# A change to a kernel

A Trainium2 kernel in Tile. Each change is traced through the code before it is run; then its result is given, and at the end why.

## The inputs

From the reference program:

~~~python
D_MODEL = 1024
BATCH = 1
SEQ = 256
DEPTH = 2
N_MIXERS = 2
N_ML_LAYERS = (DEPTH + 1) // 2
N_NSA_LAYERS = DEPTH // 2
RMS_EPS = 1e-6
LN_EPS = 1e-6
NEG_INF = -1e30
ML_INNER = 2 * D_MODEL
ML_HEADS = 4
ML_DH = ML_INNER // ML_HEADS
ML_CONV = 4
ML_QKV_BLK = 4
ML_NBLK = ML_INNER // ML_QKV_BLK
ML_CHUNK = 64
NSA_HEADS = 16
NSA_GROUPS = 4
NSA_HPG = NSA_HEADS // NSA_GROUPS
NSA_DK = 64
NSA_DV = 64
NSA_INNER = NSA_HEADS * NSA_DV
NSA_PROJ = NSA_HEADS * NSA_DK + 6 * NSA_GROUPS * NSA_DK + NSA_INNER + 3 * NSA_HEADS
ROPE_DIM = NSA_DK // 4
ROPE_THETA = 500000.0
CMP_BLOCK = 32
CMP_STRIDE = 16
CMP_HIDDEN = 2 * NSA_DK
SEL_BLOCK = 64
SEL_TOPK = 16
SEL_LOCAL = 2
SEL_FORCE = 1e9
SEL_Q_BLOCK = 16
WINDOW = 512
WIN_Q_BLOCK = 128
kernel_name = 'mlstm_nsa_interleaved_hybrid'
_drawn_inputs = setup_inputs
def setup_inputs(seed: int = 0) -> dict:
    key = jax.random.key(seed)
    ks = jax.random.split(key, 24)
    f32 = jnp.float32
    def nrm(k, shape, fan):
        return jax.random.normal(k, shape, f32) * fan ** -0.5
    def gain(k, shape):
        return 1.0 + 0.02 * jax.random.normal(k, shape, f32)
    def small(k, shape, s=0.02):
        return s * jax.random.normal(k, shape, f32)
    LM, LN = N_ML_LAYERS, N_NSA_LAYERS
    b_if = jnp.concatenate([small(ks[10], (LM, ML_HEADS), 0.1),
                            jnp.linspace(3.0, 6.0, ML_HEADS, dtype=f32)[None, :]
                            + small(ks[11], (LM, ML_HEADS), 0.01)], axis=-1)
    return {
        'x': jax.random.normal(ks[0], (BATCH, SEQ, D_MODEL), f32),
        'ml_norm': gain(ks[1], (LM, D_MODEL)),
        'ml_w_in': nrm(ks[2], (LM, D_MODEL, 2 * ML_INNER), D_MODEL),
        'ml_conv_w': nrm(ks[3], (LM, ML_CONV, ML_INNER), ML_CONV),
        'ml_conv_b': small(ks[4], (LM, ML_INNER)),
        'ml_w_q': nrm(ks[5], (LM, ML_NBLK, ML_QKV_BLK, ML_QKV_BLK), ML_QKV_BLK),
        'ml_w_k': nrm(ks[6], (LM, ML_NBLK, ML_QKV_BLK, ML_QKV_BLK), ML_QKV_BLK),
        'ml_w_v': nrm(ks[7], (LM, ML_NBLK, ML_QKV_BLK, ML_QKV_BLK), ML_QKV_BLK),
        'ml_w_if': nrm(ks[8], (LM, 3 * ML_INNER, 2 * ML_HEADS), 3 * ML_INNER),
        'ml_b_if': b_if,
        'ml_ln_w': gain(ks[12], (LM, ML_INNER)),
        'ml_skip': gain(ks[13], (LM, ML_INNER)),
        'ml_w_out': nrm(ks[14], (LM, ML_INNER, D_MODEL), ML_INNER),
        'nsa_norm': gain(ks[15], (LN, D_MODEL)),
        'nsa_w_in': nrm(ks[16], (LN, D_MODEL, NSA_PROJ), D_MODEL),
        'nsa_b_gate': small(ks[17], (LN, 3 * NSA_HEADS)),
        'nsa_cmp_pe': small(ks[18], (LN, 2, CMP_BLOCK, NSA_DK), 0.1),
        'nsa_cmp_w1': nrm(ks[19], (LN, 2, CMP_BLOCK * NSA_DK, CMP_HIDDEN), CMP_BLOCK * NSA_DK),
        'nsa_cmp_w2': nrm(ks[20], (LN, 2, CMP_HIDDEN, NSA_DK), CMP_HIDDEN),
        'nsa_w_out': nrm(ks[21], (LN, NSA_INNER, D_MODEL), NSA_INNER),
        'final_norm': gain(ks[22], (D_MODEL,)),
    }
def setup_inputs(seed=0):
    import zlib
    import numpy as np
    out = dict(_drawn_inputs(seed))
    spreads = {}
    factors = {'ml_conv_b': 3.558,
     'ml_ln_w': 5.882,
     'ml_skip': 8.0,
     'nsa_norm': 8.0,
     'nsa_b_gate': 22.888,
     'nsa_cmp_pe': 4.072,
     'final_norm': 8.0}
    for name, (base, spread) in spreads.items():
        noise = np.random.default_rng([zlib.crc32(name.encode()), seed]).standard_normal(out[name].shape)
        drawn = base * np.exp(spread * noise) if base else spread * noise
        out[name] = __import__('jax').numpy.asarray(drawn.astype(out[name].dtype))
    for name, factor in factors.items():
        out[name] = (out[name] * factor).astype(out[name].dtype)
    return out
~~~

## The kernel

This version passes the check below. Parts that the changes do not touch are left out, as marked.

~~~python
from contextlib import ExitStack
import numpy as np
import concourse.bass as bass
import concourse.tile as tile
from concourse import mybir
from concourse._compat import with_exitstack
F32 = mybir.dt.float32
F32R = mybir.dt.float32r
AF = mybir.ActivationFunctionType
OP = mybir.AluOpType
AX = mybir.AxisListType
PSUM = bass.MemoryType.PSUM
P = 128
S = 256
D = 1024
KT = D // P
NH = 4
DH = 512
H2 = 16
G = 4
NEG = -1e30
F4 = 8
M2 = 5
VA = 2
SC = 7
YM = (1,)
LOOK = 2
PSB = {"ps": 2, "pt": 2, "px": 2, "acc0": 1, "acc1": 1}
WH = 5
WR = 4
PB = 5
PV = 4
ORDER = ("c", "k", "q0", "q1", "s2", "v", "g", "d0")
MORE = 4
CG = 1
GV = ((0, 0, 0),)
NSW = 1
LAG = (0, 4)
LAGS = {1: (0, 1)}
TR = ((0, 0),)
YH = ((3, 1),)
RBA = 3
TV = (('px', 'px'), ('acc0', 'acc1'))
TC = ('px', 'px')
TK = (('acc0', 'px'),) * 3
RE = (1, 0, 1)
KE = (0, 1)
QE = (1, 1)
ZF = 1
ZT = 3
WARM = 9
N0 = 1
SQA = (2, 3)
SQP = ()
EDGES = ((1, 8), (1, 32))
XTH = 2
NOT_POOL = (0, 1, 2, 11)
BOTH = (15, 16)
BY_DMA = [(i, 1) for i in list(range(18)) + list(range(24, 48, 2)) if i not in NOT_POOL] + [(i, 0) for i in BOTH]
WI1 = range(16)
STAGES = "A0 A1 B0 A2 B1 A3 B2 B3"
_C = {}
def _cols(table, items):
    o = 0
    for name, n in items:
        table[name] = (o, o + n)
        o += n
    return o
NC_C = _cols(_C, [
    ("bm", 32), ("maskt", P), ("mask2", 2 * P),
    ("ones", 2), ("cmask", 32), ("cany", 2), ("hmask", 4), ("oh", 512),
])
_A = {}
NC_A = _cols(_A, [
    ("wqk", 128), ("wv", 64), ("wkrep", 256), ("convw", 64), ("convb", 16), ("lnw", 16),
    ("skip", 16), ("bif", 2),
])
_B = {}
NC_B = _cols(_B, [("g", 8), ("pe", 32), ("w2k", P), ("w2v", 64), ("bg", 48)])
def constants():
    c = np.zeros((P, NC_C), np.float32)
    p = np.arange(P)
    def put(name, a):
        lo, hi = _C[name]
        c[:a.shape[0], lo:hi] = a.reshape(a.shape[0], hi - lo)
    put("bm", p[:, None] // 4 == np.arange(32)[None, :])
    oh = np.zeros((64, 4, P))
    for h in range(4):
        oh[h, h] = oh[32 + h, h] = 1.0
    put("oh", oh)
    put("maskt", np.where(p[:, None] > p[None, :], NEG, 0.0))
    m = np.where(p[None, :] > p[:, None], NEG, 0.0)
    put("mask2", np.concatenate([0.0 * m, m], 1))
    put("ones", np.ones((P, 2)))
    tok = lambda a: a.reshape(2, P, -1).transpose(1, 0, 2)
    cc = np.arange(16)
    ok = (cc[None, :] * 16 + 31 <= np.arange(S)[:, None]) & (cc[None, :] < 15)
    put("cmask", tok(np.where(ok, 0.0, NEG)))
    put("cany", tok(ok.any(1, keepdims=True).astype(np.float32)))
    put("hmask", (p // 64 * 2 + p // 16 % 2)[:, None] == np.arange(4)[None, :])
    return c
def rope_rows():
    pos = np.arange(S, dtype=np.float32)
    inv = np.float32(500000.0) ** (-np.arange(0, 16, 2, dtype=np.float32) / np.float32(16))
    ang = (pos[:, None] * inv[None, :].astype(np.float32)).T
    t = np.zeros((2, 64, 2, S), np.float32)
    t[:, :, 0] = 1.0
    t[:, 0:8, 0] = t[:, 8:16, 0] = np.cos(ang)
    t[:, 0:8, 1] = -np.sin(ang)
    t[:, 8:16, 1] = np.sin(ang)
    return t.reshape(P, 2 * S)
def prep(x, ml_norm, ml_w_in, ml_conv_w, ml_conv_b, ml_w_q, ml_w_k, ml_w_v, ml_w_if, ml_b_if,
         ml_ln_w, ml_skip, ml_w_out, nsa_norm, nsa_w_in, nsa_b_gate, nsa_cmp_pe, nsa_cmp_w1,
         nsa_cmp_w2, nsa_w_out, final_norm):
    o = {}
    f = np.float32
    o["x"] = x[0]
    o["xt"] = x[0].T.reshape(KT, P, S).transpose(1, 0, 2).reshape(P, KT * S)
    o["cst"] = constants()
    a = np.zeros((P, NC_A), f)
    def put(dst, tab, name, v):
        lo, hi = tab[name]
        dst[:v.shape[0], lo:hi] = v.reshape(v.shape[0], hi - lo)
    own = lambda w: w[0].reshape(16, 32, 4, 4).transpose(1, 3, 0, 2).reshape(P, 16, 4)
    put(a, _A, "wqk", np.concatenate([own(ml_w_q), own(ml_w_k)], 2))
    put(a, _A, "wv", own(ml_w_v))
    wk = ml_w_k[0].reshape(16, 32, 16).transpose(1, 0, 2)
    put(a, _A, "wkrep", np.repeat(wk[:, None], 4, 1).reshape(P, 256))
    chan = lambda v: v.reshape(-1, P).T
    put(a, _A, "convw", ml_conv_w[0].reshape(4, 16, P).transpose(2, 0, 1))
    put(a, _A, "convb", chan(ml_conv_b[0]))
    put(a, _A, "lnw", chan(ml_ln_w[0]))
    put(a, _A, "skip", chan(ml_skip[0]))
    o["pk0"] = np.concatenate([np.eye(P, dtype=f), chan(ml_norm[0])], 1)
    put(a, _A, "bif", ml_b_if[0].reshape(2, 4).T)
    o["pka"] = a
    wif = np.repeat(ml_w_if[0].reshape(3, 16, 32, 1, 4, 8), 4, 3).transpose(0, 2, 3, 1, 4, 5).reshape(3, P, 16, 4, 8)
    o["wvbd"] = np.zeros((32, 4, 16, 32, 4), f)
    o["wvbd"][np.arange(32), :, :, np.arange(32), :] = own(ml_w_v).reshape(32, 4, 16, 4)
    o["wvbd"] = o["wvbd"].reshape(P, 16, P)
    o["wif"] = np.concatenate([np.stack([wif[0], wif[1]], 2).reshape(P, 1024), wif[2].reshape(P, 512)], 1)
    o["wi1"] = ml_w_in[0].reshape(KT, P, 16, 256).transpose(2, 1, 0, 3).reshape(16 * P, 2048)
    o["wo1"] = ml_w_out[0].reshape(4, 4, P, 2, 512).transpose(3, 0, 2, 1, 4).reshape(8 * P, 2048)
    w = nsa_w_in[0]
    q, kc, vc, ks, vs, kw, vw, z, gl = np.split(w, np.cumsum([1024] + [256] * 6 + [1024]).tolist(), 1)
    def units(m):
        n = m.shape[1]
        return m.reshape(2, 4, P, n).transpose(0, 2, 1, 3).reshape(2 * P, 4 * n)
    cat = lambda *t: np.concatenate(t, 1)
    o["wi2"] = units(cat(kc, vc))
    keys = np.stack([ks.reshape(D, G, 64), kw.reshape(D, G, 64)], 2).reshape(D, 512)
    o["wi2k"] = cat(keys, q).reshape(KT, P, 6, 256).transpose(2, 1, 0, 3).reshape(6 * P, 2048)
    o["rope"] = rope_rows()
    o["wi2v"] = np.concatenate([units(cat(vs, gl[:, :24])), units(cat(vw, gl[:, 24:]))], 0)
    o["wi2z"] = z.reshape(KT, P, 4, 256).transpose(2, 1, 0, 3).reshape(4 * P, 2048)
    o["wo2"] = nsa_w_out[0].reshape(2, 4, P, 2, 512).transpose(3, 0, 2, 1, 4).reshape(4 * P, 2048)
    o["cw1"] = nsa_cmp_w1[0].reshape(2, 16, P, P).transpose(2, 0, 1, 3).reshape(P, 4096)
    b = np.zeros((P, NC_B), f)
    put(b, _B, "g", chan(nsa_norm[0]))
    put(b, _B, "pe", nsa_cmp_pe[0].reshape(2, 16, P).transpose(2, 0, 1))
    put(b, _B, "w2k", cat(nsa_cmp_w2[0, 0], nsa_cmp_w2[0, 0]))
    put(b, _B, "w2v", nsa_cmp_w2[0, 1])
    put(b, _B, "bg", np.repeat(nsa_b_gate[0][None], P, 0))
    o["pkb"] = b
    o["fng"] = np.repeat(final_norm[None], P, 0)
    return {k: np.ascontiguousarray(v) for k, v in o.items()}
@with_exitstack
def trunk(ctx, tc, a, out, dbg=None):
    nc = tc.nc
    dbg = dbg or {}
    sb = ctx.enter_context(tc.tile_pool(name="sb", bufs=1))
    layer = [ExitStack()]
    pool = [layer[0].enter_context(tc.tile_pool(name="s1", bufs=1))]
    pp = ctx.enter_context(tc.tile_pool(name="pp", bufs=1, space=PSUM))
    uid = [0]
    def tile_of(pl, shape, dt=F32, tag=None, bufs=1, name=None):
        uid[0] += 1
        n = f"{name or tag}_{uid[0]}"
        return pl.tile(shape, dt, tag=tag or n, bufs=bufs, name=n)
    def T(*x, **k):
        return tile_of(pool[0], *x, **k)
    def TS(*x, **k):
        return tile_of(sb, *x, **k)
    def PS(shape=(P, 512), tag="ps", name="ps"):
        uid[0] += 1
        return pp.tile(list(shape), F32, tag=tag, bufs=PSB[tag], name=f"{name}_{uid[0]}")
    f32 = lambda t: t.bitcast(F32)
    V, A, GP, PE = nc.vector, nc.scalar, nc.gpsimd, nc.tensor
    def behind(ins, first):
        tc.add_manual_dep(ins.ins, first.ins.name, mybir.DependencyInfo(mybir.DependencyClass.NoSync, mybir.DependencyReason.DATA), reason="order")
    def split(hi, lo, src):
        A.activation(hi, src, AF.Copy)
        V.tensor_tensor(lo, src, f32(hi), op=OP.subtract)
    pk0 = TS([P, P + KT], name="pk0")
    nc.scalar.dma_start(pk0, a["pk0"])
    xt = [TS([P, 2, 512], name="x") for _ in range(2)]
    xch0 = [T([P, 4, S], tag="zt", bufs=ZT, name="xch0") for _ in range(2)]
    def load_x(i):
        k = slice(2 * i % 4, 2 * i % 4 + 2)
        nc.sync.dma_start(xch0[i // 2][:, k, :].rearrange("p k s -> p (k s)"), a["xt"][:, i * 2 * S:(i + 1) * 2 * S])
    x_cols = lambda tb, kt: xt[kt // 4][:, tb, (kt % 4) * P:(kt % 4 + 1) * P]
    n_res = _C["oh"][0]
    cst = TS([P, n_res], name="cst")
    pka = T([P, NC_A], name="pka")
    pkb = TS([P, NC_B], name="pkb")
    C = lambda n: cst[:, _C[n][0]:_C[n][1]]
    CA = lambda n: pka[:, _A[n][0]:_A[n][1]]
    CB = lambda n: pkb[:, _B[n][0]:_B[n][1]]
    ident = pk0[:, 0:P]
    gain1 = pk0[:, P:]
    def load_unit(src, row, nk, nn):
        hk = nk // 2
        halves = []
        for i in range(2):
            raw = TS([P, hk, nn], tag="wr", bufs=WR)
            hi = TS([P, hk, nn], F32R, tag="wh", bufs=WH)
            lo = TS([P, hk, nn], F32R, tag="wl", bufs=WH)
            parts = 1 if loaded else 2
            for j in range(parts):
                if not loaded:
                    load_x(2 * i + j)
                w = hk // parts
                k = slice(j * w, (j + 1) * w)
                o = i * hk + j * w
                nc.sync.dma_start(raw[:, k, :].rearrange("p k n -> p (k n)"), src[row * P:(row + 1) * P, o * nn:(o + w) * nn])
                A.activation(hi[:, k, :], raw[:, k, :], AF.Copy)
                if (len(loaded), i) in BY_DMA:
                    A.activation(lo[:, k, :], raw[:, k, :], AF.Copy, scale=-1.0)
                    GP.dma_start(out=lo[:, k, :].rearrange("p k n -> p (k n)"), in_=raw[:, k, :].rearrange("p k n -> p (k n)"), accum_op=OP.add)
                else:
                    V.tensor_tensor(lo[:, k, :], raw[:, k, :], f32(hi[:, k, :]), op=OP.subtract)
            halves.append((hi, lo))
        return halves
    plan = [(a["wi1"], i, KT, 256) for i in WI1] + [(a["wo1"], i, 4, 512) for i in range(8)]
# ... lines 235 to 243 left out
    def ahead(n):
        while len(loaded) < min(n, len(plan)):
            loaded.append(load_unit(*plan[len(loaded)]))
    def next_unit(src, row_, nn):
        i = used[0]
        used[0] += 1
        assert plan[i][0] is src and plan[i][1] == row_ and plan[i][3] == nn, (i, row_, nn)
        ahead(i + 1 + LOOK)
        return loaded[i]
# ... lines 253 to 258 left out
    for _ in range(WARM):
        PE.matmul(idle, warm, warm, start=True, stop=True)
    mhalf = TS([P, 8], name="mhalf")
    GP.memset(mhalf, -0.5)
    def rstd_of(ms, n, name):
        k = ms.shape[1]
        me = T([P, k], name=name + "me")
        V.tensor_scalar(me, ms, 1.0 / n, 1e-6, op0=OP.mult, op1=OP.add)
        r = T([P, k], name=name)
        GP.tensor_tensor(r, me, mhalf[:, 0:k], op=OP.pow)
        return r
    ahead(N0)
    def transposed(kts, src, gain):
        pss = [PS((P, 2, S), tag=("ps", "pt")[kt // 2 % 2]) for kt in kts[::2]]
        at = lambda kt: pss[(kt - kts[0]) // 2][:, kt % 2, :]
        for tb in range(2):
            for kt in kts:
                PE.transpose(at(kt)[:, tb * P:(tb + 1) * P], src(tb, kt), ident)
        scaled(kts, at, gain)
    def scaled(kts, at, gain):
        for kt in kts:
            A.activation(hh[:, kt, :], at(kt), AF.Copy, scale=gain[:, kt:kt + 1])
            V.scalar_tensor_tensor(hl[:, kt, :], at(kt), gain[:, kt:kt + 1], f32(hh[:, kt, :]),
                                   op0=OP.mult, op1=OP.subtract)
    def new_h():
        return [TS([P, KT, S], F32R, tag="hT", bufs=2) for _ in range(2)]
# ... lines 285 to 293 left out
    def squares(ss, n, tb):
        junk = T([P, 512], tag="sq", bufs=1, name="junk")
        A.activation(junk, xt[n][:, tb, :], AF.Square, accum_out=ss[:, tb, n:n + 1])
    def token_scale(ss, name):
        ms = T([P, 2], name=name + "ms")
        V.tensor_reduce(ms, ss, axis=AX.X, op=OP.add)
        return rstd_of(ms, D, name)
# ... lines 301 to 303 left out
    def token_rows(r, bank, **place):
        dg = T([P, 2, P], name="dg", **place)
        ps = PS((P, S), tag=bank)
        for tb in range(2):
            V.tensor_scalar(dg[:, tb, :], ident, r[:, tb:tb + 1], None, op0=OP.mult)
            last[0] = PE.matmul(ps[:, tb * P:(tb + 1) * P], onesq, dg[:, tb, :], start=True, stop=True)
        return ps, dg
# ... lines 311 to 313 left out
    def norm1():
        V.tensor_tensor(sq1[:, 0, :], sq1[:, 0, :], sq1[:, 1, :], op=OP.add)
        ps = PS((P, 2, 2))
        for tb in range(2):
            sums = PE.matmul(ps[:, tb, :], sq1[:, 0, tb * P:(tb + 1) * P], onesq[:, 0:2], start=True, stop=True)
        V.tensor_copy(rb1, token_rows(rstd_of(ps[:, :, 0], D, "r1"), "ps")[0])
        held[EDGES[0]] = sums
        held[EDGES[1]] = last[0]
        A.activation(rb1h, rb1, AF.Copy, scale=0.5)
    norm1()
    ahead(2)
# ... lines 325 to 327 left out
    def blockdiag(src, after):
        t = T([P, 4, P], tag="m2", bufs=M2)
        ins = V.tensor_tensor(t.rearrange("p c (n j) -> p c n j", j=4),
                        src[:, :, None, :].to_broadcast([P, 4, 32, 4]), bm, op=OP.mult)
        behind(ins, after)
        return t
    def project_channels(src, row, evac, tag="px"):
        halves = next_unit(src, row, 256)
        ps = PS((P, 2, S), tag=tag)
        lags = LAGS.get(used[0] - 1, LAG)
        def product(k, c, i):
            hi, lo = halves[k // 4]
            w = (lo if i == 2 else hi)[:, k % 4, c * P:(c + 1) * P]
            m = PE.matmul(ps[:, c, :], w, (hl if i == 1 else hh)[:, k, :], start=(k, c, i) == (0, 0, 0),
                          stop=(k, i) == (KT - 1, 2), skip_group_check=True)
            if (used[0] - 1, done_[0]) in held:
                behind(m, held[used[0] - 1, done_[0]])
            done_[0] += 1
# ... lines 346 to 352 left out
    SG, PG = S + 8, P + 8
# ... lines 354 to 364 left out
            def evac_x(ps, x_=xin[:, 2 * u:2 * u + 2, 3:]):
                scaled_x[h] = V.tensor_tensor(x_, ps, spread(rb1), op=OP.mult)
# ... lines 367 to 376 left out
    def small_weights():
        bdvs = folded["bdv"] = T([P, 16, PG], name="bdv")
        wifs = [T([P, 16, n // 128, 8], tag="zt", bufs=ZT, name="wif") for n in (1024, 512)]
        V.tensor_copy(cst[:, 0:1], sq1[:, 0, 0:1])
        nc.sync.dma_start(cst, a["cst"][:, 0:n_res])
        for t, o_, n in list(zip(wifs, (0, 1024), (1024, 512)))[::-1]:
            V.tensor_copy(t[:, 0, 0, 0:1], sq1[:, 0, 0:1])
            nc.sync.dma_start(t.rearrange("p a b c -> p (a b c)"), a["wif"][:, o_:o_ + n])
        for c, dep in ((slice(0, 4), sq1[:, 0, 0:1]), (slice(4, 16), rb1[:, 0:1])):
            V.tensor_copy(bdvs[:, c.start, 0:1], dep)
            nc.sync.dma_start(bdvs[:, c, 0:P], a["wvbd"][:, c, :])
        folded["wif"] = wifs
    def fold():
# ... lines 390 to 395 left out
        AT = T([P, 16, 4], name="AT")
        V.tensor_reduce(AT, atmp.rearrange("p c i j -> p c j i"), axis=AX.X, op=OP.add)
        def gate_weights(out, wgt, wif, nq):
            tmp = T([P, 16, nq * 4, 8], tag="f4", bufs=F4, name="wtmp")
            V.tensor_tensor(tmp, wif, wgt[:, :, :, None].to_broadcast([P, 16, nq * 4, 8]), op=OP.mult)
            V.tensor_reduce(out, tmp.rearrange("p c i g -> p c g i"), axis=AX.X, op=OP.add)
# ... lines 402 to 404 left out
    def heads_products(h):
        if h == 0:
            fold()
        xin = xins.pop(h)
        own = slice(4 * h, 4 * h + 4)
        bdq = blockdiag(folded["AT"][:, own, :], scaled_x[h])
        bdv = folded["bdv"][:, own, :]
        xc = T([P, 4, S], tag="f4", bufs=F4, name="xc")
        tap_w = lambda tap, c: convw[:, tap, 4 * h + c:4 * h + c + 1]
        for c in range(4):
            cbias = CA("convb")[:, 4 * h + c:4 * h + c + 1]
            A.activation(xc[:, c, :], xin[:, c, 0:S], AF.Identity, scale=tap_w(0, c), bias=cbias)
        for c in range(4):
            for tap in range(1, 4):
# ... lines 419 to 425 left out
        GP.tensor_copy(q[:, :, S:SG], folded["gq"][:, own, :])
        for c2 in range(2):
            ps = PS((P, 2, S))
            for c in range(2):
                k = 2 * c2 + c
                PE.matmul(ps[:, c, :], bdq[:, k, :], xc[:, k, :], start=True, stop=True)
            A.activation(q[:, 2 * c2:2 * c2 + 2, 0:S], ps, AF.Copy)
        v = T([P, 2, 4, PG], tag="f4", bufs=F4, name="v")
        rest = PS((P, 2, PG), tag="acc0")
        for tb in range(2):
            ps = PS((P, 3, PG), tag="pt")
            for c in range(4):
                PE.matmul(ps[:, c, :] if c < 3 else rest[:, tb, :], xin[:, c, 3 + tb * P:3 + (tb + 1) * P],
                          bdv[:, c, :], start=True, stop=True)
            A.activation(v[:, tb, 0:3, :], ps, AF.Copy)
        A.activation(v[:, :, 3, :], rest, AF.Copy)
        V.tensor_tensor(gva, gva, v[:, :, :, P:PG], op=OP.add)
        ps = PS()
# ... lines 444 to 446 left out
        sc = T([P, 384], tag="sc", bufs=SC)
        A.activation(sc[:, 0:S], ps[:, 0:S], AF.Copy, scale=DH ** -0.5)
        A.activation(sc[:, S:384], ps[:, SG:SG + P], AF.Copy, scale=DH ** -0.5)
        V.tensor_tensor(gsc, gsc, ps[:, P:P + 2 * PG].rearrange("p (t n) -> p t n", t=2)[:, :, P:PG], op=OP.add)
        xcs.append(xc)
        vs1.append(v)
        scs.append(sc)
    def silu_z1(h):
        z = zt_[h] = T([P, 4, S], name="z")
        for u in range(2):
            def evac_z(ps, z=z[:, 2 * u:2 * u + 2, :]):
                V.tensor_tensor(z, ps, spread(rb1), op=OP.mult)
                A.activation(z, z, AF.Silu)
            project_channels(a["wi1"], 8 + 2 * h + u, evac_z)
    for stage in STAGES.split():
        {"A": heads_x, "B": heads_products, "Z": silu_z1}[stage[0]](int(stage[1]))
    ident_r = TS([P, P], F32R, name="ident_r")
# ... lines 464 to 468 left out
    def split_v(h):
        vsps.append([T([P, 2, DH], F32R, tag="r4", bufs=8, name="vsp") for _ in range(2)])
        hi, lo = (t.rearrange("p t (c n) -> p t c n", c=4) for t in vsps[h])
        src = vs1[h][:, :, :, 0:P]
        A.activation(hi, src, AF.Copy)
        V.tensor_tensor(lo, src, f32(hi), op=OP.subtract)
    for h in range(VA):
        split_v(h)
    gsum = T([P, 2, 8], name="gsum")
    V.tensor_reduce(gsum, gva.rearrange("p t c g -> p t g c"), axis=AX.X, op=OP.add)
    V.tensor_tensor(gsum, gsum, gsc, op=OP.add)
# ... lines 480 to 485 left out
    row = lambda i: rows[:, i, :]
# ... lines 487 to 497 left out
    GP.memset(half1, 0.5)
    A.activation(t1, t1, AF.Tanh, scale=0.5)
    A.activation(t1, t1, AF.Ln, scale=-0.5, bias=half1)
    mn = row(1)
    V.tensor_scalar(mn, fb, 0.0, None, op0=OP.min)
    V.tensor_tensor(mn, mn, t1, op=OP.add)
    Fc = row(2)
    V.tensor_tensor_scan(Fc, mn, zrow, 0.0, OP.add, OP.add)
    V.scalar_tensor_tensor(gm[0:NH, :], ip, bif[0:NH, 0:1], Fc, op0=OP.add, op1=OP.subtract)
    Mr = row(3)
    V.tensor_tensor_scan(Mr, gm[0:NH, :], zrow, 0.0, OP.max, OP.max)
    A.activation(negm[0:NH, 0:S], Mr, AF.Copy, scale=-1.0)
    V.scalar_tensor_tensor(negm[32:32 + NH, 0:S], Mr, -1.0, f32(negm[0:NH, 0:S]), op0=OP.mult, op1=OP.subtract)
    for i in (0, 32):
        A.activation(negm[i:i + NH, S:384], f32(negm[i:i + NH, P:S]), AF.Copy)
    m_ = row(0)
    V.tensor_tensor(m_, Fc, Mr, op=OP.add)
    A.activation(gm[32:32 + NH, :], m_, AF.Exp, scale=-1.0)
    gcol = T([P, 2, 64], name="gcol")
    ps = PS((P, 2, 64))
# ... lines 518 to 521 left out
    nc.scalar.dma_start(oh_.rearrange("p h m -> p (h m)"), a["cst"][0:64, n_res:])
    oh = T([64, 4, P], F32R, tag="m2", bufs=M2, name="oh")
    GP.tensor_copy(oh, oh_)
    hns = []
    for h in range(NH):
# ... lines 527 to 530 left out
        wb = wbd[:, 0:384]
        PE.matmul(wb, oh[:, h, :], negm, start=True, stop=False)
        PE.matmul(wbd.rearrange("p (a b) -> p a b", b=P)[:, 0:3:2, :], ident_r, maskt_r, start=False, stop=True)
        w = T([P, 384], tag="sc", bufs=SC)
        A.activation(w[:, 0:S], wb[:, 0:S], AF.Exp, bias=gcol[:, 0, h:h + 1])
        A.activation(w[:, S:384], wb[:, S:384], AF.Exp, bias=gcol[:, 1, h:h + 1])
        V.tensor_tensor(w, w, scs[h], op=OP.mult)
        ws = [T([P, 384], F32R, tag="sc", bufs=SC) for _ in range(2)]
        split(*ws, w)
        w2 = T([P, P], tag="w2", bufs=2, name="w2")
        V.tensor_tensor(w2, w[:, P:S], w[:, S:384], op=OP.add)
        den = wbd[:, 384:388].rearrange("p (t n) -> p t n", t=2)
        num = [PS(tag=t) for t in (("pt", "pt"), ("acc0", "acc1"))[h % 2]]
        for tb in range(2):
            blocks = ((0, 0),) if tb == 0 else ((0, P), (1, S))
            PE.matmul(den[:, tb, :], w2 if tb else w[:, 0:P], C("ones"), start=True, stop=True)
            three = [(jb, o, i, j) for jb, o in blocks for i, j in ((0, 0), (0, 1), (1, 0))]
            for t in three:
# ... lines 549 to 564 left out
        V.tensor_tensor(t, r, r, op=OP.mult)
# ... lines 566 to 569 left out
        GP.tensor_tensor(s, r, t, op=OP.mult)
        GP.tensor_tensor(nb, nb, t, op=OP.mult)
        hn = T([P, 2, DH], tag="f4", bufs=F4, name="hn")
        for tb in range(2):
            A.activation(hn[:, tb, :], num[tb], AF.Identity, scale=s[:, tb:tb + 1], bias=nb[:, tb:tb + 1])
        hns.append(hn)
        GP.tensor_tensor(xcs[h], xcs[h], CA("skip")[:, 4 * h:4 * h + 4, None].to_broadcast([P, 4, S]), op=OP.mult)
    lnw = CA("lnw")
    ys = []
    for h in range(NH):
        z = zt_[h] if h in zt_ else T([P, 4, S], tag="zt", bufs=ZT, name="z")
        for u in range(0 if h in zt_ else 2):
            def evac_z(ps, z=z[:, 2 * u:2 * u + 2, :]):
                V.tensor_tensor(z, ps, spread(rb1h), op=OP.mult)
                A.activation(ps, z, AF.Tanh)
                V.scalar_tensor_tensor(z, ps, 1.0, z, op0=OP.add, op1=OP.mult)
            project_channels(a["wi1"], 8 + 2 * h + u, evac_z)
        y = xcs[h]
        for c2 in range(2):
            ps = PS((P, 2, S))
            for c in range(2):
                for tb in range(2):
                    PE.transpose(ps[:, c, tb * P:(tb + 1) * P],
                                 hns[h][:, tb, (2 * c2 + c) * P:(2 * c2 + c + 1) * P], ident)
            for c in range(2):
                k = 2 * c2 + c
                V.scalar_tensor_tensor(y[:, k, :], ps[:, c, :], lnw[:, 4 * h + k:4 * h + k + 1], y[:, k, :],
                                       op0=OP.mult, op1=OP.add)
        (GP if h in YM else V).tensor_tensor(y, y, z, op=OP.mult)
        yh = T([P, 4, S], F32R, tag="r4", bufs=8)
        yl = T([P, 4, S], F32R, tag="r4", bufs=8)
        A.activation(yh, y, AF.Copy)
        V.tensor_tensor(yl, y, f32(yh), op=OP.subtract)
        ys.append((yh, yl))
    def out_project(src, nq, ys, each, order, tags, before=None, merged=False):
        accs, finish = {}, []
        for n, kq in order:
            if before:
                before(n, kq)
            if kq == 0:
                accs[n] = [[(slice(i * w, (i + 1) * w), PS((P, w), tag=t)) for i, t in enumerate(ts)]
                           for ts in tags[n] for w in (512 // len(ts),)]
            halves = next_unit(src, n * nq + kq, 512)
            yh, yl = ys[kq][:2]
            def block(tb, k, part, n=n, kq=kq, halves=halves, yh=yh, yl=yl, which=(0, 1, 2)):
                hi, lo = halves[k // 2]
                lh, ll = (t[:, k, tb * P:(tb + 1) * P] for t in (yh, yl))
                first, last = kq == 0 and k == 0, kq == nq - 1 and k == 3
                cols, acc = part
                three = [(lh, hi), (lh, lo), (ll, hi)]
                if last and (n, tb) not in TR:
                    three = three[::-1]
                for i, (l, r) in enumerate(three):
                    if i not in which:
                        continue
                    PE.matmul(acc, l, r[:, k % 2, cols], start=first and i == 0, stop=last and i == 2)
# ... lines 626 to 649 left out
    def after_block(n, tb, cols):
        squares(ss2, n, tb)
    gain2 = CB("g")
    def before_unit(n, kq):
        nonlocal hh, hl
        if (n, kq) == (1, 1):
            hh, hl = new_h()
            transposed(range(4), x_cols, gain2)
# ... lines 658 to 665 left out
    pool[0] = ctx.enter_context(tc.tile_pool(name="s2", bufs=1))
    transposed(range(4, 8), x_cols, gain2)
    r2 = token_scale(ss2, "r2")
    ps, dg = token_rows(r2, "acc0", tag="p0", bufs=PB)
# ... lines 670 to 672 left out
    if RBA & 1:
        A.activation(rb8, ps, AF.Copy, scale=0.125)
    else:
        V.tensor_scalar(rb8, ps, 0.125, None, op0=OP.mult)
    rbh = T([P, S], name="rbh")
    if RBA & 2:
        A.activation(rbh, ps, AF.Copy, scale=0.5)
    else:
        V.tensor_scalar(rbh, ps, 0.5, None, op0=OP.mult)
    rp = T([P, 2], name="rp")
    V.tensor_tensor(dg, rb.rearrange("p (s r) -> p r s", r=2), ident[:, None, :].to_broadcast([P, 2, P]), op=OP.mult)
    V.tensor_reduce(rp, dg, axis=AX.X, op=OP.add)
    def project_tokens(units, nn, tokens, evac, tags=("px", "px")):
        ps = [PS(tag=t) for t in tags]
        for i, (src, r_) in enumerate(units):
            halves = next_unit(src, r_, nn)
            for k0, low in ((0, False), (0, True), (2, False), (2, True)):
                for k in (k0, k0 + 1):
                    kt = 4 * i + k
                    hi, lo = halves[k // 2]
                    for t in range(2):
                        lh, ll = tokens(hh, kt, t), tokens(hl, kt, t)
                        o_ = ps[t][:, 0:nn]
                        if low:
                            PE.matmul(o_, lh, lo[:, k % 2, :], start=False, stop=kt == KT - 1)
                        else:
                            PE.matmul(o_, lh, hi[:, k % 2, :], start=kt == 0, stop=False)
                            PE.matmul(o_, ll, hi[:, k % 2, :], start=False, stop=False)
        for t in range(2):
            evac(t, ps[t][:, 0:nn])
    blocks = lambda h_, kt, t: h_[:, kt, t * P:(t + 1) * P]
    parity = lambda h_, kt, t: h_[:, kt, :].rearrange("p (s r) -> p r s", r=2)[:, t, :]
    trig = T([P, 2, S], name="trig")
    nc.scalar.dma_start(trig.rearrange("p a s -> p (a s)"), a["rope"])
    swaps = [T([P, 2, S], name="swap") for _ in range(NSW)]
    for t in swaps:
        GP.memset(t, 0.0)
    turn = lambda i: trig[:, i, None, :].to_broadcast([P, 2, S])
    def heads8(row, rbt, out, n, tags=("px", "px")):
        rot = T([P, 4, S], tag="khl", bufs=2, name="rot")
        for u in range(2):
            sw = swaps[(2 * n + u) % NSW]
            o_, r_ = (t[:, 2 * u:2 * u + 2, :] for t in (out, rot))
            project_channels(a["wi2k"], row + u, lambda ps: V.tensor_tensor(o_, ps, spread(rbt), op=OP.mult), tags[u])
            for r in range(2):
                for j in range(2):
                    to, fr = 64 * r + 8 * j, 64 * r + 8 - 8 * j
                    nc.sync.dma_start(sw[to:to + 8], o_[fr:fr + 8])
            (GP, V)[RE[0]].tensor_tensor(r_, o_, turn(0), op=OP.mult)
            (GP, V)[RE[1]].tensor_tensor(sw, sw, turn(1), op=OP.mult)
            (GP, V)[RE[2]].tensor_tensor(r_, r_, sw, op=OP.add)
        return rot
    half = lambda t, r: t[64 * r:64 * r + 64]
    ka, kb = (T([P, G, 2, S], F32R, name=n) for n in ("ka", "kb"))
    def keys():
        rot = heads8(0, rb, T([P, 4, S], tag="khl", bufs=2, name="kraw"), 0, TK[0])
        for br in range(2):
            for r in (br, 1 - br):
                A.activation(half(ka, r)[:, :, br, :], half(rot, br), AF.Copy)
            for r in range(2):
                (GP, V)[KE[r]].tensor_tensor(half(kb, r)[:, :, br, :], half(rot, br), f32(half(ka, br)[:, :, br, :]), op=OP.subtract)
    qts, qus = [], []
    def queries(hc):
        qu = T([P, 4, S], tag="qu", bufs=2, name="qu")
        rot = heads8(2 + 2 * hc, rb8, qu, 1 + hc, TK[1 + hc])
        qt = [T([P, 4, S], F32R, tag="qt", bufs=4, name="qt") for _ in range(2)]
        for r in range(2):
            A.activation(half(qt[r], r), half(rot, r), AF.Copy)
            (GP, V)[QE[r]].tensor_tensor(half(qt[r], 1 - r), half(rot, r), f32(half(qt[r], r)), op=OP.subtract)
        qts.append(qt)
        qus.append(qu)
    gt = T([P, 2, 48], name="gt")
    gv = gt.rearrange("p t (h k) -> p t h k", k=3)
    def scores(g, c2):
        pr = {}
        sums = T([P, 2, 2, 2], tag="sums", bufs=4)
        for kk in range(2):
            for tb in range(2):
                w_ = P * (tb + 1)
                ps = PS((P, 2, S))
                o_ = ps[:, :, 0:w_]
                lq = qts[g // 2][kk][:, 2 * (g % 2) + c2, tb * P:(tb + 1) * P]
                PE.matmul(o_, lq, ka[:, g, :, 0:w_], start=True, stop=False)
                PE.matmul(o_, lq, kb[:, g, :, 0:w_], start=False, stop=True)
                nm = T([P, 2], tag="nm", bufs=4)
                p_ = T([P, 2, w_], tag=f"p{tb}", bufs=PB, name="p_")
                for br in range(2):
                    V.tensor_tensor_reduce(p_[:, br, :], ps[:, br, 0:w_], causal[:, S - w_:S], scale=-1.0, scalar=3e38,
                                           op0=OP.add, op1=OP.min, accum_out=nm[:, br:br + 1])
                    A.activation(p_[:, br, :], p_[:, br, :], AF.Exp, scale=-1.0, bias=nm[:, br:br + 1],
                                 accum_out=sums[:, kk, tb, br:br + 1])
                pr[kk, tb] = p_
        return pr, sums
    def gated(g, c2, pr_sums):
        pr, sums = pr_sums
        V.reciprocal(sums, sums)
        for (kk, tb), p_ in pr.items():
            for br in range(2):
                (V if (kk, tb, br) in GV else GP).tensor_scalar(p_[:, br, :], p_[:, br, :], sums[:, kk, tb, br:br + 1],
                                 gv[:, tb, 4 * g + 2 * c2 + kk, br + 1:br + 2], op0=OP.mult, op1=OP.mult)
        return pr
    def values(g, pr):
        two = g == G - 1
        ogs = [PS((P, 1, S), tag=f"acc{c2}") for c2 in range(2)] if two else [PS((P, 2, S), tag="acc0")]
        def gate(og, n, o):
            y = T([P, n, S], tag="y", name="y")
            og = og.rearrange("p (n s) -> p n s", n=n) if len(og.shape) == 2 else og
            o2 = o + 2 * (g % 2)
            for c in ((slice(0, P), slice(P, S)) if (g, o) in YH else (slice(0, S),)):
                V.tensor_tensor(y[:, :, c], og[:, :, c], zs[g][:, o:o + n, c], op=OP.mult)
                split(*(t[:, o2:o2 + n, c] for t in ys2[g // 2]), y[:, :, c])
        def compressed_part(og, c2, stop):
            for i in range(2):
                PE.matmul(og, vbd[i][:, g, 2 * c2:2 * c2 + 2, :].rearrange("p r d -> p (r d)"),
                          pct[g // 2][:, g % 2, :, :].rearrange("p t c -> p (t c)"),
                          start=False, stop=stop and i == 1, skip_group_check=True)
        for c2 in range(2):
            og = ogs[c2][:, 0, :] if two else ogs[0][:, c2, :]
            pt0 = [T([P, 2, S], tag="pv", bufs=PV, name="pt0") for _ in range(2)]
            pt1 = T([P, 2, 2, P], tag="pv", bufs=PV, name="pt1")
            for br in range(2):
                pt = PS((P, 2, S), tag="pt")
                for kk in range(2):
                    for tb in range(2):
                        PE.transpose(pt[:, kk, tb * P:(tb + 1) * P], pr[c2][kk, tb][:, br, 0:P], ident)
                if br == 0:
                    A.activation(pt0[br], pt, AF.Copy)
                else:
                    V.tensor_copy(pt0[br], pt)
            pt = PS((P, 2, 2, P), tag="pt")
            for br in range(2):
                for kk in range(2):
                    PE.transpose(pt[:, br, kk, :], pr[c2][kk, 1][:, br, P:S], ident)
            A.activation(pt1, pt, AF.Copy)
            for br in range(2):
                for r in range(2):
                    PE.matmul(og[64 * r:64 * r + 64, :], vv[:, 0, br, g, :], pt0[br][:, r, :],
                              start=(two or c2 == 0) and br == 0, stop=False, skip_group_check=True)
            for br in range(2):
                for r in range(2):
                    PE.matmul(og[64 * r:64 * r + 64, P:S], vv[:, 1, br, g, :], pt1[:, br, r, :],
                              start=False, stop=False, skip_group_check=True)
            if two:
                compressed_part(og, c2, True)
                gate(ogs[c2], 1, c2)
        if not two:
            for c2 in range(2):
                compressed_part(ogs[0][:, c2, :], c2, c2 == 1)
            gate(ogs[0], 2, 0)
    def silu_z(g):
        z = T([P, 2, S], tag="z", bufs=4, name="z2")
        def evac(ps):
            V.tensor_tensor(z, ps, spread(rbh), op=OP.mult)
            A.activation(ps, z, AF.Tanh)
            V.scalar_tensor_tensor(z, ps, 1.0, z, op0=OP.add, op1=OP.mult)
        project_channels(a["wi2z"], g, evac)
        zs.append(z)
    zs, pct = [], []
    pairs = [(g, c2) for g in range(G) for c2 in range(2)]
    pr = {}
    gc = T([P, 2, H2], name="gc")
    kcb = T([P, G, 2, 16], name="kcb")
    vbd = [T([P, G, 4, 64], F32R, name="vbd") for _ in range(2)]
    vv = T([P, 2, 2, G, 64], name="vv")
    gl = T([P, 2, 48], name="gl")
    def values_gates():
        for br in range(2):
            def evac_v(tb, ps, br=br):
                A.activation(vv[:, tb, br, :, :].rearrange("p g d -> p (g d)"), ps[:, 0:256], AF.Copy, scale=r2[:, tb:tb + 1])
                V.tensor_scalar(gl[:, tb, 24 * br:24 * br + 24], ps[:, 256:280], r2[:, tb:tb + 1], None, op0=OP.mult)
            project_tokens([(a["wi2v"], 2 * br), (a["wi2v"], 2 * br + 1)], 280, blocks, evac_v,
                           tags=TV[br])
        V.tensor_tensor(gt, gl, CB("bg")[:, None, :].to_broadcast([P, 2, 48]), op=OP.add)
        A.activation(gt, gt, AF.Exp, scale=-1.0)
        V.tensor_scalar(gt, gt, 1.0, None, op0=OP.add)
        V.reciprocal(gt, gt)
        V.tensor_tensor(gc, gv[:, :, :, 0], C("cany")[:, :, None].to_broadcast([P, 2, H2]), op=OP.mult)
    def compressed_keys_values():
        cs = T([P, 2, G, 2, 64], tag="khl", bufs=2, name="cs")
        project_tokens([(a["wi2"], 0), (a["wi2"], 1)], 512, parity,
                       lambda t, ps: A.activation(cs[:, :, :, t, :], ps.rearrange("p (v g d) -> p v g d", v=2, g=G), AF.Copy,
                                                  scale=rp[:, t:t + 1]), tags=TC)
        w1t = []
        for kv in range(2):
            for hf in range(2):
                t = T([P, 8, P], tag="wa", bufs=4, name="cw1")
                nc.scalar.dma_start(t.rearrange("p a b -> p (a b)"), a["cw1"][:, kv * 2048 + hf * 1024:kv * 2048 + (hf + 1) * 1024])
                w1t.append(t)
        pe_ = CB("pe").rearrange("p (v l) -> p v l", v=2)
        hps = PS((P, P), tag="acc1")
        fs = []
        for kv in range(2):
            ps = PS((P, G, P), tag="pt")
            for g in range(G):
                PE.transpose(ps[:, g, :], cs[:, kv, g, :, :].rearrange("p r d -> p (r d)"), ident)
            f = T([P, 16, G, 16], tag=("cf", "qt")[kv], bufs=(1, 4)[kv], name="fl")
            fs.append(f)
            GP.memset(f, 0.0)
            for g in range(G):
                src = ps[:, g, 0:128].rearrange("p (c l) -> p l c", l=8)
                for lh_ in range(2):
                    V.tensor_tensor(f[:, 8 * lh_:8 * lh_ + 8, g, 0:15], src[:, :, lh_:lh_ + 15],
                                    pe_[:, kv, 8 * lh_:8 * lh_ + 8, None].to_broadcast([P, 8, 15]), op=OP.add)
        for lp in range(16):
            for kv in range(2):
                PE.matmul(hps[64 * kv:64 * kv + 64, :], fs[kv][:, lp, :, :].rearrange("p g c -> p (g c)"),
                          w1t[2 * kv + lp // 8][:, lp % 8, :], start=lp == 0, stop=lp == 15)
        h1 = T([P, P], tag="t1", bufs=3, name="h1")
        V.tensor_copy(h1, hps)
        he = T([P, P], tag="t1", bufs=3, name="he")
        A.activation(he, hps, AF.Exp, scale=-1.0)
        V.tensor_scalar(he, he, 1.0, None, op0=OP.add)
        V.reciprocal(he, he)
        V.tensor_tensor(h1, h1, he, op=OP.mult)
        h1T = T([P, P], tag="t1", bufs=3, name="h1T")
        ps = PS((P, P), tag="acc1")
        PE.transpose(ps, h1, ident)
        V.tensor_copy(h1T, ps)
        GP.memset(kcb, 0.0)
        ps = PS((P, G, 16), tag="acc1")
        PE.matmul(ps.rearrange("p g c -> p (g c)"), CB("w2k"), h1T[:, 0:64], start=True, stop=True)
        for r in range(2):
            V.tensor_copy(kcb[64 * r:64 * r + 64, :, r, :], ps[64 * r:64 * r + 64, :, :])
        h1r = T([P, G, 8, 16], tag="cf", name="h1r")
        V.tensor_copy(h1r, h1T[:, 64:128].rearrange("p (g c) -> p g c", g=G)[:, :, None, :].to_broadcast([P, G, 8, 16]))
        ps = PS((P, G, 64), tag="acc1")
        for g in range(G):
            PE.matmul(ps[:, g, :], h1r[:, g, :, :].rearrange("p h c -> p (h c)"), CB("w2v"), start=True, stop=True)
        vc = [T([P, G, 64], F32R, name="vc") for _ in range(2)]
        split(*vc, ps)
        for b_, v_ in zip(vbd, vc):
            for r in range(4):
                GP.tensor_scalar(b_[:, :, r, :], f32(v_), C("hmask")[:, r:r + 1], None, op0=OP.mult)
    cmv = C("cmask").rearrange("p (t c) -> p t c", t=2)
    def compressed(hc):
        pct.append(T([P, 2, 2, P], F32R, name="pct"))
        ps = PS((P, S), tag="acc1")
        for m in range(4):
            PE.matmul(ps[32 * m:32 * m + 32, :], kcb[:, 2 * hc + m // 2, :, :].rearrange("p r c -> p (r c)"),
                      qus[hc][:, m, :], start=True, stop=True)
        st = T([P, S], tag="p0", bufs=PB, name="st")
        A.activation(st, ps, AF.Copy)
        ps = PS((P, 2, 8, 16), tag="acc1")
        for tb in range(2):
            PE.transpose(ps[:, tb, :, :].rearrange("p h c -> p (h c)"), st[:, tb * P:(tb + 1) * P], ident)
        sh = [P, 2, 8, 16]
        pc = T(sh, tag="pc")
        V.tensor_tensor(pc, ps, cmv[:, :, None, :].to_broadcast(sh), op=OP.add)
        mx = T([P, 2, 8], tag="pcm")
        bx = mx[:, :, :, None].to_broadcast(sh)
        V.tensor_reduce(mx, pc, axis=AX.X, op=OP.max)
        V.tensor_tensor(pc, pc, bx, op=OP.subtract)
        A.activation(pc, pc, AF.Exp)
        V.tensor_reduce(mx, pc, axis=AX.X, op=OP.add)
        V.reciprocal(mx, mx)
        V.tensor_tensor(mx, mx, gc[:, :, 8 * hc:8 * hc + 8], op=OP.mult)
        V.tensor_tensor(pc, pc, bx, op=OP.mult)
        ph = T([P, 8, 2, 32], F32R, tag="cf", name="ph")
        pairs_ = pc.rearrange("p t (m r) c -> p (t m) (r c)", r=2)
        A.activation(ph[:, :, 0, :], pairs_, AF.Copy)
        V.tensor_tensor(ph[:, :, 1, :], pairs_, f32(ph[:, :, 0, :]), op=OP.subtract)
        pt = PS((P, 2, 2, P), tag="acc1").bitcast(F32R)
        for tb in range(2):
            for m in range(2):
                PE.transpose(pt[:, m, tb, :], ph[:, 4 * tb + 2 * m:4 * tb + 2 * m + 2, :, :].rearrange("p m q c -> p (m q c)"), ident_r)
        A.activation(pct[hc], pt, AF.Copy)
    done = 0
    def ahead_scores(n, now):
        nonlocal done
        for pair in pairs[done:n]:
            pr[pair] = scores(*pair)
            if now:
                pr[pair] = gated(*pair, pr[pair])
        done = max(done, n)
    ungated = 0
    for step in ORDER:
        if step == "k":
            keys()
        elif step in ("q0", "q1"):
            queries(int(step[1]))
        elif step == "v":
            values_gates()
        elif step == "c":
            compressed_keys_values()
        elif step in ("d0", "d1"):
            compressed(int(step[1]))
        elif step[0] == "s":
            ahead_scores(int(step[1:]), False)
        elif step == "g":
            for pair in pairs[ungated:done]:
                pr[pair] = gated(*pair, pr[pair])
            ungated = done
    ys2 = [[T([P, 4, S], F32R, tag="wa", bufs=4, name="y2") for _ in range(2)] for _ in range(2)]
    for g in range(G):
        if g == CG and "d1" not in ORDER:
            compressed(1)
        if ZF:
            silu_z(g)
        ahead_scores(min(8, 2 * g + 2 + MORE), True)
        if not ZF:
            silu_z(g)
        values(g, [pr[g, 0], pr[g, 1]])
    fng = T([P, 2, 512], tag="khl", bufs=2, name="fng")
    nc.scalar.dma_start(fng.rearrange("p n c -> p (n c)"), a["fng"])
    ss3 = T([P, 2, 2], name="ss3")
    xg = [T([P, 512], tag="p1", bufs=PB, name="xg") for _ in range(2)]
    def after_block2(n, tb, cols):
        x_ = xt[n][:, tb, :]
        junk = PS(tag="pt", name="junk")
        A.activation(junk, x_, AF.Square, scale=1 / 32, accum_out=ss3[:, tb, n:n + 1])
        part = lambda i: ss3[:, tb, i:i + 1]
        if n == 0:
            V.tensor_scalar(part(0), part(0), 1e-6, None, op0=OP.add)
            if tb == 0:
                GP.tensor_tensor(xg[tb], x_, fng[:, n, :], op=OP.mult)
            return
        if tb == 1:
            V.tensor_tensor(xg[tb], xt[0][:, tb, :], fng[:, 0, :], op=OP.mult)
        r3 = T([P, 1], name=f"r3{tb}")
        GP.tensor_tensor(part(1), part(1), part(0), op=OP.add)
        GP.tensor_tensor(r3, part(1), mhalf[:, 0:1], op=OP.pow)
        rows_ = slice(tb * P, (tb + 1) * P)
        o_ = T([P, 512], tag="p1", bufs=PB, name="o")
        A.activation(o_, xg[tb], AF.Copy, scale=r3)
        nc.scalar.dma_start(out[rows_, 0:512], o_)
        o_ = T([P, 512], tag="p1", bufs=PB, name="o")
# ... lines 999 to 1001 left out
_OUT = ((S, D), "float32")
def kernel(**inputs):
# ... lines 1004 to 1011 left out
    for name, v in arrays.items():
        feed[f"in_{name}_dram"] = v
        args[name] = nc.dram_tensor(f"in_{name}_dram", v.shape, _mybir.dt.from_np(v.dtype), kind="ExternalInput").ap()
    out = nc.dram_tensor("out_0_dram", _OUT[0], _mybir.dt.from_np(np.dtype(_OUT[1])), kind="ExternalOutput").ap()
# ... lines 1016 to 1020 left out
~~~

## The check

Each version is built for the chip and then run in the instruction-level simulator with its race detector on. The run must end, and the outputs must be finite and agree with the reference within bounds. A version can fail by a data race, a semaphore race, a deadlock, NaN or inf, wrong values, a read of memory that it has not written, or a refusal by the build. The simulator fills memory that was never written with NaN and refuses most reads of bytes that still belong to an earlier tile. Tile gives a tile its slot at its first write; tiles of one tag take their slots in the order in which the code first writes them, while other ready work may be reordered; a deadlock over slots is found when the kernel is built.

## Change 1, to the kernel above

~~~diff
--- before.py
+++ after.py
@@ -68,7 +68,7 @@
     return o
 NC_C = _cols(_C, [
     ("bm", 32), ("maskt", P), ("mask2", 2 * P),
-    ("ones", 2), ("cmask", 32), ("cany", 2), ("hmask", 4), ("oh", 512),
+    ("ones", 2), ("cmask", 32), ("cany", 2), ("hmask", 2), ("oh", 512),
 ])
 _A = {}
 NC_A = _cols(_A, [
@@ -97,7 +97,7 @@
     ok = (cc[None, :] * 16 + 31 <= np.arange(S)[:, None]) & (cc[None, :] < 15)
     put("cmask", tok(np.where(ok, 0.0, NEG)))
     put("cany", tok(ok.any(1, keepdims=True).astype(np.float32)))
-    put("hmask", (p // 64 * 2 + p // 16 % 2)[:, None] == np.arange(4)[None, :])
+    put("hmask", (p // 16 % 2)[:, None] == np.arange(2)[None, :])
     return c
 def rope_rows():
     pos = np.arange(S, dtype=np.float32)
@@ -783,8 +783,9 @@
                 split(*(t[:, o2:o2 + n, c] for t in ys2[g // 2]), y[:, :, c])
         def compressed_part(og, c2, stop):
             for i in range(2):
-                PE.matmul(og, vbd[i][:, g, 2 * c2:2 * c2 + 2, :].rearrange("p r d -> p (r d)"),
-                          pct[g // 2][:, g % 2, :, :].rearrange("p t c -> p (t c)"),
+                pair_ = slice(64 * c2, 64 * c2 + 64)
+                PE.matmul(og, vbd[i][pair_, g, :, :].rearrange("p r d -> p (r d)"),
+                          pct[g // 2][pair_, g % 2, :, :].rearrange("p t c -> p (t c)"),
                           start=False, stop=stop and i == 1, skip_group_check=True)
         for c2 in range(2):
             og = ogs[c2][:, 0, :] if two else ogs[0][:, c2, :]
@@ -832,7 +833,7 @@
     pr = {}
     gc = T([P, 2, H2], name="gc")
     kcb = T([P, G, 2, 16], name="kcb")
-    vbd = [T([P, G, 4, 64], F32R, name="vbd") for _ in range(2)]
+    vbd = [T([P, G, 2, 64], F32R, name="vbd") for _ in range(2)]
     vv = T([P, 2, 2, G, 64], name="vv")
     gl = T([P, 2, 48], name="gl")
     def values_gates():
@@ -898,11 +899,11 @@
         ps = PS((P, G, 64), tag="acc1")
         for g in range(G):
             PE.matmul(ps[:, g, :], h1r[:, g, :, :].rearrange("p h c -> p (h c)"), CB("w2v"), start=True, stop=True)
-        vc = [T([P, G, 64], F32R, name="vc") for _ in range(2)]
-        split(*vc, ps)
-        for b_, v_ in zip(vbd, vc):
-            for r in range(4):
-                GP.tensor_scalar(b_[:, :, r, :], f32(v_), C("hmask")[:, r:r + 1], None, op0=OP.mult)
+        for r in range(2):
+            mine = C("hmask")[:, r:r + 1]
+            hi, lo = (t[:, :, r, :] for t in vbd)
+            A.activation(hi, ps, AF.Copy, scale=mine)
+            V.scalar_tensor_tensor(lo, ps, mine, f32(hi), op0=OP.mult, op1=OP.subtract)
     cmv = C("cmask").rearrange("p (t c) -> p t c", t=2)
     def compressed(hc):
         pct.append(T([P, 2, 2, P], F32R, name="pct"))
~~~

### Trace

1. The diff, hunk by hunk.
- `_C`: `hmask` goes from 4 to 2 columns; `oh`, `NC_C` and `n_res` move down by 2.
- `constants()`: `hmask[p, r]` becomes `p // 16 % 2 == r`.
- `compressed_part`: both operands are cut to partitions `64*c2 : 64*c2+64`; K is 64; the output `og` (tags `acc0`, `acc1`) keeps 128 partitions and 256 columns.
- `vbd`: `[P, G, 4, 64]` becomes `[P, G, 2, 64]`, F32R, pool `s2`.
- `compressed_keys_values`: `vc` and eight GpSimd instructions go; ScalarE and VectorE write `vbd[0]` and `vbd[1]` from `ps` (tag `acc1`), scaled by `mine`.

2. Table offsets. The columns are `bm` 0-32, `maskt` 32-160, `mask2` 160-416, `ones` 416-418, `cmask` 418-450, `cany` 450-452, `hmask` 452-454, `oh` 454-966. `put` reshapes a `[128, 2]` array to width 2. `cst` is `[P, n_res]`, loaded from `a["cst"][:, 0:n_res]`, and `oh_` is loaded from `[0:64, n_res:]`, still 512 wide. Every printed use follows `_C`. `mine` starts at byte 1808 or 1812 of `cst`, a multiple of 4.

3. The rows of `pct`. In `compressed`, `pc` is `[P, t, 8 heads, 16]`, and `pairs_` is `p (t m) (r c)` with head = 2m + r. `ph[:, :, 0, :]` holds the high part and `ph[:, :, 1, :]` the low part. The transpose input `ph[:, 4*tb+2*m : 4*tb+2*m+2]` is flattened as `(m q c)`, so output partition p = 64·m' + 32·q + 16·r + c. Thus `p // 64` is the pair, `p // 32 % 2` the high or low part, `p // 16 % 2` the head in the pair. The pair index is c2, and `pct[hc][:, g % 2]` selects the group.

4. Is the product unchanged? `h1r` repeats the 16 compressed columns 8 times, so `ps[p, g, d]` depends on p only through `p % 16`. The old mask was 1 where `p // 64 * 2 + p // 16 % 2 == 2*c2 + r'`, that is, `p // 64 == c2` and `p // 16 % 2 == r'`. The new slice supplies the first condition and the new mask the second.
- c2 = 0: rows 0-15 and 32-47 feed output partitions 0-63; rows 16-31 and 48-63 feed 64-127.
- c2 = 1: rows 64-79 and 96-111 feed 0-63; rows 80-95 and 112-127 feed 64-127.
The dropped rows had zero weight. The stationary operand is 64 × (2·64 = 128), and the moving operand is 64 × 256. The sums match.

5. The split. `hi = F32R(ps · mine)` and `lo = ps · mine − f32(hi)`. With mine = 1 this equals `split`; with mine = 0 both are 0, `ps` being finite. Trips r = 0 and r = 1 write `[:, :, 0, :]` and `[:, :, 1, :]` of both tiles, on all 128 partitions and all 4 groups, so every byte of `vbd` is written. Step "c" is first in `ORDER`, before any `values`.

6. Operand legality of the new writers. The activation reads PSUM, takes a `[128, 1]` SBUF pointer as scale and writes SBUF. The `scalar_tensor_tensor` has one PSUM tensor input, one SBUF tensor input and an SBUF pointer scalar; the Trainium skill, "PSUM — Partial Sum Buffer", allows one PSUM tensor input. `mine` and `hi` both start at partition 0. The shapes are `[P, 4, 64]` on all three tensors. The strided step of 128 elements stays inside the 512-element row. These operands are legal.

7. Ordering of the readers of `ps`. ScalarE and VectorE read one bank four times in turn. Tile serialises accesses of two engines to one bank within a tensor, and `lo` depends on `hi` through the read of `f32(hi)`. The removed block takes with it the waits of GpSimd on `vc` and `cst`, and of TensorE on GpSimd; TensorE now waits on ScalarE and VectorE through `vbd`. `cst` was loaded in layer one. The next `acc1` tile (`TK`, `TV` or `compressed`) waits for the release of `ps`, which needs only ScalarE and VectorE work issued earlier, so no slot cycle forms. SBUF use falls.

8. Tile position of the new matmuls. For c2 = 1, `vbd[i][64:128]` and `pct[...][64:128]` both start at partition 64. The Trainium skill, "TensorE: Matmul & The Clock Gate", requires the row position to match the operands' start at 0, 32, 64 or 96. It does. So c2 = 0 is the row tile at 0 and c2 = 1 is the row tile at 64, where the old code used the full 128 rows for both.

9. Do two row tiles write one bank? For g = 0, 1, 2, `two` is false and `ogs = [PS((P, 2, S), tag="acc0")]`: 2 × 256 × 4 = 2048 bytes, exactly one bank. The closing loop is `for c2 in range(2): compressed_part(ogs[0][:, c2, :], c2, c2 == 1)`. For g = 0 TensorE receives:
- c2 = 0, i = 0: rows 0-63, bytes 0-1023, all four quadrants;
- c2 = 0, i = 1: rows 0-63, the same bytes;
- c2 = 1, i = 0: rows 64-127, bytes 1024-2047, the same bank and quadrants;
- c2 = 1, i = 1: rows 64-127.
The second and third are adjacent and lie in different row tiles of one tiling mode. They touch different columns, so no data dependency joins them, and their inputs `vbd` and `pct[0]` are ready together. Tile gives two TensorE instructions queue order only, which does not suffice across row tiles. The tensor page of step 8 says that matmuls in distinct row groups run concurrently, starting about 4 ns apart. The Trainium skill, "PSUM — Partial Sum Buffer", says that different row tiles may not access one bank at once, that software must synchronise them, and that the collision error was measured from 4 fp32 columns up; these have 256. No `behind` or wait stands between them in the printed lines. This is a bank conflict at g = 0, repeated at g = 1 and g = 2.

10. g = 3. `ogs` are two tiles on `acc0` and `acc1`, each padded to a bank. The row tile at 0 writes `acc0` and the row tile at 64 writes `acc1`, so these two do not share a bank. The matmuls before them in the same tile use all 128 rows, and matmuls complete in program order.

11. Written-bits. `start=True` comes only on the first `vv` matmul per half, clearing the bank on that half's two quadrants. The later `vv` matmuls set the bits of their columns, and the new matmuls with `start=False` add on all four quadrants. The sums are not affected by the change of K.

12. Left-out lines. The definitions of `causal`, `bm` and `maskt_r` and the body of `kernel` are left out; the finding rests on the printed `values` and `compressed_part`.

13. Weighing. Layout, arithmetic, coverage, operand legality and slots all close. The fault that remains is step 9: unordered writes from row tiles 0 and 64 into the single `acc0` bank, present in three of four groups and first met at g = 0. A refusal by the build of the K = 64 F32R matmul, or of this pairing, is possible but not shown by any printed line. The forecast is a PSUM bank conflict reported as a data race.

Verdict before the run: it fails with a data race (chance of passing: 30 in 100).

### Result

The version failed with a data race.

~~~text
PsumBankConflict: PSUM bank conflict (core 0): PE WRITE(ps_598_3360) and the earlier PE WRITE(ps_598_3360) both use PSUM bank 5, partitions 0-31, and nothing orders them: the earlier instruction is PE instruction #1845 and engine PE is only synchronized with PE instructions through #1830. PSUM collision: two Tensor Engine matmuls from different row tiles (stationary operands at SBUF partitions 0 and 64, tiling mode 64x128) write the same PSUM bank quadrant (partitions 0-127 and 0-127) without ordering. The PE array runs different row tiles of one tiling mode concurrently; on trn2 this is NRT error 1004 (PSUM_COLLISION) at 4 or more fp32 columns per matmul and silently wrong sums at 1-2 columns.
Prior Instruction I-3420 :  PE Matmult out=[dt.float32@ps_598_3360_set:[[512, 128], [1, 256]]] in=[dt.float32r@pct_526_3076_set:[[512, 64], [1, 256]], dt.float32r@vbd_386_2199_set:[[512, 64], [1, 128]]] start_tensor_calc=False stop_tensor_calc=False tile_size=(64, 128) tile_position=(0, 0) 
Current Instruction I-3421 :  PE Matmult out=[dt.float32@ps_598_3360_set+256:[[512, 128], [1, 256]]] in=[dt.float32r@pct_526_3076_set+32768:[[512, 64], [1, 256]], dt.float32r@vbd_385_2198_set+32768:[[512, 64], [1, 128]]] start_tensor_calc=False stop_tensor_calc=False tile_size=(64, 128) tile_position=(64, 0) 
~~~

## Trying a fix

Step 9 found this fault. I-3420 is c2 = 0, i = 1 at tile_position (0, 0); I-3421 is c2 = 1, i = 0 at (64, 0), offset 256, both in bank 5 through ps_598_3360. Each row tile needs its own accumulator, as g = 3 already has.

~~~diff
--- before.py
+++ after.py
@@ -773,6 +773,5 @@
         return pr
     def values(g, pr):
-        two = g == G - 1
-        ogs = [PS((P, 1, S), tag=f"acc{c2}") for c2 in range(2)] if two else [PS((P, 2, S), tag="acc0")]
+        ogs = [PS((P, 1, S), tag=f"acc{c2}") for c2 in range(2)]
         def gate(og, n, o):
             y = T([P, n, S], tag="y", name="y")
@@ -789,5 +788,5 @@
                           start=False, stop=stop and i == 1, skip_group_check=True)
         for c2 in range(2):
-            og = ogs[c2][:, 0, :] if two else ogs[0][:, c2, :]
+            og = ogs[c2][:, 0, :]
             pt0 = [T([P, 2, S], tag="pv", bufs=PV, name="pt0") for _ in range(2)]
             pt1 = T([P, 2, 2, P], tag="pv", bufs=PV, name="pt1")
@@ -809,16 +808,11 @@
                 for r in range(2):
                     PE.matmul(og[64 * r:64 * r + 64, :], vv[:, 0, br, g, :], pt0[br][:, r, :],
-                              start=(two or c2 == 0) and br == 0, stop=False, skip_group_check=True)
+                              start=br == 0, stop=False, skip_group_check=True)
             for br in range(2):
                 for r in range(2):
                     PE.matmul(og[64 * r:64 * r + 64, P:S], vv[:, 1, br, g, :], pt1[:, br, r, :],
                               start=False, stop=False, skip_group_check=True)
-            if two:
-                compressed_part(og, c2, True)
-                gate(ogs[c2], 1, c2)
-        if not two:
-            for c2 in range(2):
-                compressed_part(ogs[0][:, c2, :], c2, c2 == 1)
-            gate(ogs[0], 2, 0)
+            compressed_part(og, c2, True)
+            gate(ogs[c2], 1, c2)
     def silu_z(g):
         z = T([P, 2, S], tag="z", bufs=4, name="z2")
~~~

Row tile 0 now writes only acc0 and row tile 64 only acc1 in every group; each tile is read out before its slot is reused. No PSUM slot is added. The new risk is acc1, shared with compressed(1) at g = 1, but that call comes between two values calls and its tiles drain first. The y tile shrinks to one pair. A conflict between the full-row and 64-row modes remains possible, though the message shows none before I-3420. Chance of passing: 88 in 100.

The patched version passed the check.

The pass confirms that separate accumulators for the two row tiles satisfy the check in all groups, beside the full-row `vv` products; the patched version was not run on a chip. The patch cures the fault and keeps the change. It gives up the shared bank and the joined gate of groups 0 to 2, which now also occupy `acc1` and call `gate` once per pair. No other printed place needs mending.

## Why change 1 failed

The rule comes from the message and from the PSUM page cited in step 9, which agree: different row tiles of one tiling mode must not write one bank quadrant unsynchronised, disjoint columns or not. At 256 columns a chip would report error 1004 (not run). Before the change every matmul in `compressed_part` spanned all 128 rows, so queue order sufficed in the shared bank.

The trace in hindsight. The forecast was right, and step 9 decided it.

One detail is false. Step 7 lists the next `acc1` tile as "`TK`, `TV` or `compressed`"; `TK` holds only `acc0` and `px`, and by `ORDER` the next is from `TV[1]`. The conclusion stands.

The doubt of step 13 is settled: the build accepted the K = 64 F32R matmul. The patched version keeps the two-column mask, the 64-row slices and the new writers, so its pass bears out the sums of steps 4, 5 and 11. It also ran the arrangement of step 10, now in every group.

To carry over. When a change cuts a matmul's operands to a partition range, list the row tile, bank and quadrants of each neighbouring matmul. Two row tiles of one tiling mode that write one bank quadrant need explicit ordering even when their columns are disjoint; giving each row tile its own bank removes the need.
